# A change to a kernel

A Trainium2 kernel in raw Bass. Each change is traced through the code before it is run; then its result is given, and at the end why.

## The inputs

From the reference program:

~~~python
D_MODEL = 1024
BATCH = 1
SEQ = 256
DEPTH = 2
DEC_BATCH = 8
DEC_SEQ = 8
PAST_LEN = 256
PAGE_SIZE = 128
N_RET_LAYERS = DEPTH // 2
N_MOBA_LAYERS = DEPTH - N_RET_LAYERS
RET_HEADS = 4
RET_DK = D_MODEL // RET_HEADS
RET_DV = 2 * RET_DK
RET_VW = RET_HEADS * RET_DV
RET_CHUNK = 128
ROPE_BASE = 10000.0
MOBA_HEADS = 8
MOBA_HD = D_MODEL // MOBA_HEADS
MOBA_W = MOBA_HEADS * MOBA_HD
MOBA_BLOCK = 256
MOBA_TOPK = 3
MOBA_Q_BLOCK = 64
REL_BUCKETS = 32
REL_MAX_DIST = 128
EPS = 1e-6
kernel_name = "yoco_retention_moba_step"
_drawn_inputs = setup_inputs
def setup_inputs(seed: int = 0) -> dict:
    key = jax.random.key(seed)
    ks = jax.random.split(key, 20)
    n_pages = PAST_LEN // PAGE_SIZE
    n_used = DEC_BATCH * n_pages
    n_phys = n_used + n_used // 4
    def nrm(k, shape, scale):
        return jax.random.normal(k, shape, jnp.float32) * scale
    def gain(k, shape):
        return 1.0 + 0.02 * jax.random.normal(k, shape, jnp.float32)
    ret_in_w = 2 * RET_HEADS * RET_DK + 2 * RET_VW
    return {
        "x_prompt": nrm(ks[0], (BATCH, SEQ, D_MODEL), 1.0),
        "x_sample": nrm(ks[1], (DEC_BATCH, DEC_SEQ, D_MODEL), 1.0),
        "state_ret": nrm(ks[2], (N_RET_LAYERS, DEC_BATCH, RET_HEADS, RET_DK, RET_DV), RET_DK ** -0.5),
        "cache_k": nrm(ks[3], (n_phys, PAGE_SIZE, MOBA_HEADS, MOBA_HD), 1.0),
        "cache_v": nrm(ks[4], (n_phys, PAGE_SIZE, MOBA_HEADS, MOBA_HD), 1.0),
        "page_table": jax.random.permutation(ks[5], n_phys)[:n_used].reshape(DEC_BATCH, n_pages).astype(jnp.int32),
        "ret_norm_w": gain(ks[6], (N_RET_LAYERS, D_MODEL)),
        "ret_w_in": nrm(ks[7], (N_RET_LAYERS, D_MODEL, ret_in_w), D_MODEL ** -0.5),
        "ret_gn_w": gain(ks[8], (N_RET_LAYERS, RET_HEADS, RET_DV)),
        "ret_w_out": nrm(ks[9], (N_RET_LAYERS, RET_VW, D_MODEL), RET_VW ** -0.5),
        "kv_norm_w": gain(ks[10], (D_MODEL,)),
        "w_kv": nrm(ks[11], (D_MODEL, 2 * MOBA_W), D_MODEL ** -0.5),
        "k_norm_w": gain(ks[12], (MOBA_HD,)),
        "moba_norm_w": gain(ks[13], (N_MOBA_LAYERS, D_MODEL)),
        "moba_w_in": nrm(ks[14], (N_MOBA_LAYERS, D_MODEL, 2 * MOBA_W), D_MODEL ** -0.5),
        "q_norm_w": gain(ks[15], (N_MOBA_LAYERS, MOBA_HD)),
        "moba_w_out": nrm(ks[16], (N_MOBA_LAYERS, MOBA_W, D_MODEL), MOBA_W ** -0.5),
        "rel_bias": nrm(ks[17], (REL_BUCKETS, MOBA_HEADS), 0.5),
    }
def setup_inputs(seed=0):
    import zlib
    import numpy as np
    out = dict(_drawn_inputs(seed))
    spreads = {}
    factors = {'ret_gn_w': 5.472,
     'kv_norm_w': 2.907,
     'k_norm_w': 3.073,
     'moba_norm_w': 8.0,
     'q_norm_w': 8.0}
    for name, (base, spread) in spreads.items():
        noise = np.random.default_rng([zlib.crc32(name.encode()), seed]).standard_normal(out[name].shape)
        drawn = base * np.exp(spread * noise) if base else spread * noise
        out[name] = __import__('jax').numpy.asarray(drawn.astype(out[name].dtype))
    for name, factor in factors.items():
        out[name] = (out[name] * factor).astype(out[name].dtype)
    return out
~~~

## The kernel

This version passes the check below. Parts that the changes do not touch are left out, as marked.

~~~python
import math
from contextlib import ExitStack
import numpy as np
import concourse.bass as bass
from concourse import mybir
F32 = mybir.dt.float32
F32R = mybir.dt.float32r
I32 = mybir.dt.int32
ALU = mybir.AluOpType
ACT = mybir.ActivationFunctionType
AX = mybir.AxisListType
P = 128
D = 1024
KT = D // P
TP, TS = 256, 64
T = TP + TS
NSEQ, NEW = 8, 8
RH, DK, DV = 4, 256, 512
MH, HD = 8, 128
PAST, PAGE = 256, 128
NPG = PAST // PAGE
# ... lines 22 to 25 left out
RAW = 3
NST = 8
NCP = 4
FAR = PAST + NEW - 1
LINE = 392
TOK = [(0, P), (P, P), (TP, TS)]
# ... lines 32 to 38 left out
C_KDP = C_QD + RH * TS
# ... lines 40 to 43 left out
def shape_constants():
    half = DK // 2
# ... lines 46 to 49 left out
    scale = DK ** -0.5
# ... lines 51 to 56 left out
    same = (t[:, None] // NEW == t[None, :] // NEW) & (t[None, :] >= t[:, None])
    gap = np.maximum(t[None, :] - t[:, None], 0)
    c[:TS, C_DS:C_QD] = (np.where(same, 1, 0)[:, None, :] * np.exp(lg[None, :, None] * gap[:, None, :]) * scale).reshape(TS, -1)
    c[:, C_QD:C_KDP] = np.exp((t % NEW + 1)[None, :] * lg[:, None]).reshape(1, -1)
    for tile in range(2):
# ... lines 62 to 68 stand in the diff
    n = np.maximum(dist, 1).astype(np.float32)
    big = exact + (np.log(n / np.float32(exact)) / np.float32(math.log(MAX_DIST / exact))
                   * np.float32(BUCKETS - exact)).astype(np.int32)
# ... lines 72 to 79 stand in the diff
    return (3, 3, 3, 4, 3, 4)[n]
def tile_order(kind, a, b):
    return (2, 0, 1) if (kind, a, b) == ("mo", 1, 1) else tuple(range(TILES[kind]))
def make_schedule():
    chunks, steps, use, used = [], [], {}, [0] * 8
    def fill(bank, *key):
        use[(*key, bank)] = used[bank]
        used[bank] += 1
    tiles, tile_bank = [0], {}
    def chunk(kind, a, b, gaps):
# ... lines 90 to 97 left out
        for i in tile_order(kind, a, b):
            if i in starts:
                steps.append(("WS", c + 1, starts[i]))
            if whole == c and paired:
                at = tile_bank[c, i]
            else:
                at = tile_bank[whole, i] = tiles[0] % 3
# ... lines 105 to 120 left out
    banks = {"RP": (3,), "KT": (3, 4), "SC": (5,), "OP": (6, 7), "SF": (3, 4), "FX": (5,), "XC": (), "UP": (6, 7, 3, 4), "NA": (), "SS": (5,), "SR": (), "SG": (), "SM": (),
             "GNA": (), "US": (), "SH": (), "BT": (6,), "NORM": (7,), "QS": (), "QSS": (7,), "QR": (), "KP": (), "KS": (),
             "KX": (6, 7), "SN": (4,), "MB": (), "SE": (), "SA": (), "SD": (), "SB": (), "PV": (), "YC": (), "YT": (5,), "PG": (), "YA": (), "YB": (),
             "A": (3,), "B": (4,), "C": (6,), "W": (), "SQ": (), "NS": (), "RMS": (), "MP": (), "ME": (), "NB": (),
             "ST": (), "PN": (), "QT": (7,), "XR": ()}
    def add(*s):
        for b in banks[s[0]]:
# ... lines 128 to 138 stand in the diff
            fill(xr_bank(s[1]), *s)
        if s == ("PV", 0):
            fill(7, "OSM")
# ... lines 142 to 164 left out
    for at, step in ((0, ("XC", 3, 0)), (0, ("XC", 3, 1)), (1, ("SH", 2)), (4, ("FX", 3)), (4, ("GNA", 3)), (5, ("SG", 3)),
                     (6, ("SS", 3)), (8, ("SR", 3)), (9, ("SM", 3)), (11, ("SH", 3)), (13, ("UP", 3, 0)), (16, ("UP", 3, 1)),
                     (19, ("UP", 3, 2)), (22, ("UP", 3, 3)), (24, ("US", 3))):
# ... lines 168 to 185 left out
    g = [(mid[n], end[n]) for n in range(MH)]
    for c in range(4):
        chunk("mq", c, 0, g[2 * c:2 * c + 2])
    g = [[] for _ in range(30)]
# ... lines 190 to 205 stand in the diff
    g[29] += [("SD", 0), ("SD", 1)]
    g = halves(g)
# ... lines 208 to 211 left out
    for n, at in enumerate((6, 6, 9, 9, 12, 12, 15, 15, 21, 21, 24, 24, 27, 27, 30, 30)):
# ... lines 213 to 220 left out
        for lag, kind in ((4, "A"), (7, "B"), (9, "C")):
# ... lines 222 to 225 left out
    for n, at in enumerate((27, 28, 30, 30, 31, 31)):
# ... lines 227 to 237 left out
def build(nc, a):
# ... lines 239 to 241 left out
    with ctx:
        def sb(name, shape, dt=F32, stack=ctx):
            return stack.enter_context(nc.sbuf_tensor(name, shape, dt))
        def sem(name):
            return ctx.enter_context(nc.semaphore(name))
# ... lines 247 to 255 left out
        scr = sb("scr", [P, KT, T], F32, shared)
# ... lines 257 to 264 left out
        ident, own = eye[:, 0:P], eye[:, P:P + 4]
        wcols = sb("wcols", [P, 48])
# ... lines 267 to 270 left out
        W_RET, W_KV, W_MOBA, W_GN, W_Q = 0, 8, 16, 24, 40
# ... lines 272 to 327 left out
        cache = mb("cache", [P, NCP, D])
        mkT = mb("mkT", [P, MH, T])
        mqT = mb("mqT", [P, MH, T])
        mvp = mb("mvp", [P, 2, D])
        mvs = mb("mvs", [P, D])
        rows = mb("rows", [P, 3, 512])
        ktc = mb("ktc", [P, 2, MH, P])
        tb = mb("tb", [P, MH, TP])
        bs = mb("bs", [P, 2, PAST + NEW])
        bn = mb("bn", [P, 4, TS])
# ... lines 338 to 350 stand in the diff
        key_sq = scr.ap().rearrange("p k t -> p (k t)")[:, 0:512]
        th = rows.ap().rearrange("p t e -> p (t e)").rearrange("p (s x) -> p s x", s=2)[:, :, 0:T]
# ... lines 353 to 355 left out
        rsq, nmxs, dens = small[:, 0:20], small[:, 20:24], small[:, 24:28]
# ... lines 357 to 359 left out
        bank = [ctx.enter_context(nc.psum_tensor(f"bank{i}", [P, 512], F32)) for i in range(8)]
# ... lines 361 to 363 left out
        scratch = nc.dram_tensor("bias_lines", (P, MH, LINE), F32, kind="Internal").ap()
# ... lines 365 to 371 left out
        bank_read = [sem(f"bank_read{i}") for i in range(8)]
# ... lines 373 to 395 left out
        act_steps, dve_steps, pool_steps = sem("act_steps"), sem("dve_steps"), sem("pool_steps")
        table_loaded, knw_loaded, pages_loaded = sem("table_loaded"), sem("knw_loaded"), sem("pages_loaded")
# ... lines 398 to 403 stand in the diff
        pv_done = sem("pv_done")
        key_sq_done, key_sum_done, kss_done = sem("key_sq_done"), sem("key_sum_done"), sem("kss_done")
        rows_stored, pair_half = sem("rows_stored"), sem("pair_half")
        sa_max, sa_exp, sa_done = sem("sa_max"), sem("sa_exp"), sem("sa_done")
# ... lines 408 to 410 left out
        q_done, gate_done, tanh_done = sem("q_done"), sem("gate_done"), sem("tanh_done")
        yf_done, yfs_done = sem("yf_done"), sem("yfs_done")
        stored = sem("stored")
        class Steps:
            def __init__(self, eng, s):
                self.eng, self.s, self.n = eng, s, 0
            def __call__(self, ins):
                ins.then_inc(self.s, 1)
                self.n += 1
            def wait(self):
                self.eng.wait_ge(self.s, self.n)
        def await_free(pe, b, *key):
            if use[(*key, b)]:
                pe.wait_ge(bank_read[b], use[(*key, b)])
        def await_full(eng, b, *key):
            eng.wait_ge(bank_full[b], use[(*key, b)] + 1)
        def await_read(eng, b, *key):
            eng.wait_ge(bank_read[b], use[(*key, b)] + 1)
        def await_lo(eng, c, n):
            if c == 0 and n == 3:
# ... lines 431 to 446 stand in the diff
        lo_parts = [s for s in steps if s[0] in ("YB", "PG")]
        def y_hi(*step):
# ... lines 449 to 451 left out
        def await_ret_over(eng):
            for s in range(RH * NSEQ - NST, RH * NSEQ):
                eng.wait_ge(st_stored[s % NST], 16 * (s // NST + 1))
            eng.wait_ge(fin_stored, 16 * RH)
            eng.wait_ge(y_lo_done, RH)
# ... lines 457 to 477 left out
        def chunk_source(c):
            kind, h, i = chunks[c]
            if kind in PAIRED:
                src, off = {"rv": (a["ret_w_in"][0], 2 * RH * DK), "mk": (a["w_kv"], 0), "mv": (a["w_kv"], D),
# ... lines 482 to 489 left out
            src, off = {"mq": (a["moba_w_in"][0], 0), "mg": (a["moba_w_in"][0], D)}[kind]
# ... lines 491 to 504 left out
        def _(sp):
            n_stored = [0]
            skew = MH * LINE - 1
# ... lines 508 to 510 left out
            def load_chunk(c):
# ... lines 512 to 516 left out
                to, src = chunk_view(w_raw, c, c % RAW), chunk_source(c)
                sp.dma_start(to, src).then_inc(w_loaded[c % RAW], 16)
            def load_state(s):
# ... lines 520 to 523 left out
                elif s < 3:
                    await_full(sp, KT - 1, "X", KT - 1)
# ... lines 526 to 533 left out
            def load_pair(pair):
                load_state(2 * pair)
                load_state(2 * pair + 1)
            def store_pair(pair):
# ... lines 538 to 552 stand in the diff
            sp.dma_start(st[:, 1, 0:D // 2], x_rows[1][:, 0:D // 2]).then_inc(x_loaded[1], 16)
            sp.dma_start(st[0:TS, 2, 0:D // 2], x_rows[2][:, 0:D // 2]).then_inc(x_loaded[2], 16)
            sp.dma_start(to[:, 2:4], src[:, 2:4]).then_inc(first_w_loaded, 16)
            sp.dma_start(st[:, 1, D // 2:D], x_rows[1][:, D // 2:D]).then_inc(x_rest[0], 16)
            sp.dma_start(st[0:TS, 2, D // 2:D], x_rows[2][:, D // 2:D]).then_inc(x_rest[1], 16)
            sp.dma_start(to[:, 0:2], src[:, 0:2]).then_inc(second_w_loaded, 16)
            sp.dma_start(to[:, 4:8], src[:, 4:8]).then_inc(w_loaded[0], 16)
# ... lines 560 to 566 left out
            for step in steps:
                kind = step[0]
                if kind == "CHUNK":
# ... lines 570 to 577 left out
                    if 6 <= c < 10:
                        if c == 6:
                            sp.wait_ge(line_stored, 16)
                        r0 = P // 4 * (c - 6)
# ... lines 582 to 621 left out
                elif kind == "UP":
                    pair = 4 * step[1] + step[2]
# ... lines 624 to 635 left out
                elif kind == "ME" and 1 <= step[1] <= NCP:
                    if step[1] == 1:
                        sp.wait_ge(pages_loaded, 16)
                        await_ret_over(sp)
                        sp.dma_start(knw[:, :], bass.AP(a["k_norm_w"].tensor, 0, [[0, P], [1, HD]])).then_inc(knw_loaded, 16)
                    load_page(step[1] - 1)
# ... lines 642 to 651 stand in the diff
                        load_page(n + 3)
                    if n == 10:
                        await_full(sp, 5, "QSS")
                        sp.dma_start(tb[:, :, :], bass.AP(scratch.tensor, FAR - P, [[skew, P], [LINE, MH], [1, TP]]))\
                            .then_inc(tb_loaded, 16)
                elif kind == "KX" and step[1] % 2 == 0:
                    p = step[1] // 2
                    for t, (c0, m) in enumerate(TOK):
                        await_read(sp, *tile_use("mk", 3 * p + t))
                        sp.dma_start(k_out[t][:, 512 * p:512 * p + 512], rows[0:m, t, :]).then_inc(rows_stored, 16)
# ... lines 662 to 680 left out
        def _(pe):
            def close(mm, b):
                mm.then_inc(bank_full[b], 1)
# ... lines 684 to 759 left out
            for step in steps:
# ... lines 761 to 861 left out
                elif kind == "UP":
                    h, pair = step[1:]
# ... lines 864 to 868 left out
                    for q in range(4):
                        rows_at = slice(32 * q, 32 * q + 32)
# ... lines 871 to 885 left out
                elif kind == "QS":
                    g = step[1]
                    pe.wait_ge(q_sq_done, 4 * g + 4)
                    if g == 0:
                        pe.wait_ge(wide_cleared, 1)
                        await_free(pe, 5, "QSS")
# ... lines 892 to 894 left out
                    if g:
# ... lines 896 to 898 left out
                        close(mm, 5)
                elif kind == "QT":
                    await_read(pe, 5, "QSS")
                    await_free(pe, 7, *step)
# ... lines 903 to 944 stand in the diff
                        key_columns(i, 1)
                    for i in range(2):
                        close(key_columns(i, 2), 6 + i)
                elif kind == "SN":
# ... lines 949 to 959 stand in the diff
                    pe.wait_ge(sa_done, pair + 1)
# ... lines 961 to 968 stand in the diff
                    if m == 0:
# ... lines 970 to 981 stand in the diff
                elif kind == "PN":
                    pe.wait_ge(pads_cleared, 1)
                    await_read(pe, sb_bank(3), "SB", 3)
# ... lines 985 to 991 left out
                elif kind == "YT":
                    await_free(pe, 5, *step)
# ... lines 994 to 1027 left out
        def _(act):
# ... lines 1029 to 1050 left out
            for step in steps:
# ... lines 1052 to 1083 left out
                elif kind == "ST":
# ... lines 1085 to 1089 left out
                    if n == 0:
                        act.wait_ge(sums_done, 2)
                        act.activation(rms[:, 0:2], rms[:, 0:2], ACT.Sqrt, bias=eps[:, 0:1], scale=1.0 / D).then_inc(roots_done, 1)
                        act.activation(rms[0:TS, 2:3], rms[0:TS, 2:3], ACT.Sqrt, bias=eps[0:TS, 0:1], scale=1.0 / D)\
                            .then_inc(roots_done, 1)
                    act.activation(xn_hi[:, ks_at, T:T + TS], xn_lo[:, ks_at, TP:T].bitcast(F32), ACT.Copy).then_inc(stack_done, 1)
                elif kind == "RP":
                    for kt in range(4, KT):
                        keep(kt)
                elif kind == "ME":
# ... lines 1100 to 1112 stand in the diff
                    done(act.activation(rms[:, 3:4], eps[:, 0:1], ACT.Sqrt))
                    flat = scr.ap().rearrange("p k t -> p (k t)")
                    act.wait_ge(x_loaded[0], 16)
                    done(act.activation(flat[:, 0:D], st[:, 0, :], ACT.Square, accum_out=rms[:, 0:1]))
                    act.wait_ge(wrow_turned, 1)
                    act.activation(wcols[:, 0:8], bank[3][:, 384:392], ACT.Copy).then_inc(wcols_done, 1)
                    act.wait_ge(x_loaded[1], 16)
                    done(act.activation(flat[:, D:D + D // 2], st[:, 1, 0:D // 2], ACT.Square, accum_out=rms[:, 1:2]))
                elif kind == "NORM":
                    def scaled(kt):
                        if kt < 2:
                            await_read(act, kt, "X", kt)
                        else:
                            await_full(act, kt, "X", kt)
                        src = xT[:, kt, :] if kt < 2 else bank[kt][:, 0:T]
                        act.activation(xn_hi[:, kt, 0:T], src, ACT.Copy,
                                       scale=wcols[:, W_RET + kt:W_RET + kt + 1]).then_inc(x_hi_done, 1)
# ... lines 1130 to 1155 left out
                elif kind == "TILE":
                    c, i, b = step[1:]
                    what, h, part = chunks[c]
                    if what in ("rq", "ro") and i == 1 and (what == "ro" or h) and part == 0 and (what == "rq" or h == 0):
                        last = h - 1 if what == "rq" else RH - 1
# ... lines 1161 to 1279 left out
                elif kind == "SH":
# ... lines 1281 to 1284 left out
                    act.activation(y_parts(h)[0], y_now(h), ACT.Copy).then_inc(y_hi_done, 1)
                elif kind == "MB":
                    await_ret_over(act)
                elif kind == "QR":
                    await_full(act, 5, "QSS")
                    act.activation(q_rows, bank[5][:, 0:TP + P], ACT.Copy).then_inc(bank_read[5], 1)
                elif kind == "QT":
                    await_full(act, 7, *step)
                    roots = rsq[:, 0:16].rearrange("p (i j t) -> p t j i", i=2, j=4)
                    for t in range(2):
                        act.activation(roots[:, t], bank[7][:, P * t:P * t + P].rearrange("p (j m) -> p j m", m=32)[:, :, 0:2],
                                       ACT.Sqrt, bias=eps[:, 1:2])
# ... lines 1297 to 1316 stand in the diff
                    b = sb_bank(p)
# ... lines 1318 to 1328 stand in the diff
                    await_full(act, xr_bank(n), *step)
                    act.wait_ge(pv_done, 13 + t)
                    act.activation(residual(n), bank[xr_bank(n)][0:m, :], ACT.Copy).then_inc(bank_read[xr_bank(n)], 1)
                elif kind == "YC":
                    await_full(act, 7, "OSM")
                    act.activation(ops, bank[7][:, :], ACT.Copy).then_inc(bank_read[7], 1)
                elif kind == "A":
                    h = step[1]
                    act.wait_ge(a_max, h + 1)
                    for n, cols in enumerate((slice(0, TP), slice(TP, TP + P))):
                        ins = act.activation(pp[:, h % 2, cols], pp[:, h % 2, cols], ACT.Exp, bias=nmx[:, h % 2, n:n + 1],
                                             accum_out=den[:, h % 2, n:n + 1])
                    ins.then_inc(a_exp, 1)
# ... lines 1342 to 1363 left out
        def _(dve):
# ... lines 1365 to 1396 left out
            for step in steps:
# ... lines 1398 to 1578 left out
                elif kind == "FX":
                    await_full(dve, 5, *step)
                    for g in range(2):
                        new = scr[:, 0:4, TP + TS // 2 * g:TP + TS // 2 * g + TS // 2].rearrange("p e (j t) -> p e j t", j=4)
                        out = bank[5][:, :].rearrange("p (e j x) -> p e j x", e=4, j=4)
                        ins = dve.tensor_copy(new, out[:, :, :, NEW * g:NEW * g + NEW])
# ... lines 1585 to 1606 left out
                elif kind == "SG":
# ... lines 1608 to 1610 left out
                    for e in range(4):
                        w = wcols[:, W_GN + 4 * h + e:W_GN + 4 * h + e + 1]
                        ins = dve.scalar_tensor_tensor(scr[:, e, :], scr[:, e, :], w, gs[:, e, :], ALU.mult, ALU.mult)
# ... lines 1614 to 1632 left out
                elif kind == "BT":
                    await_full(dve, 6, *step)
                    done(dve.memset(line[:, :], MASKED))
                    done.wait()
                    dve.tensor_copy(line[:, 0:FAR + 1], bank[6][0:MH, 0:FAR + 1]).then_inc(bank_read[6], 1)
                elif kind == "QT":
                    await_read(dve, 7, *step)
                    done(dve.reciprocal(rsq[:, :], rsq[:, :]))
# ... lines 1641 to 1691 stand in the diff
                    if h == 0:
                        dve.wait_ge(tb_loaded, 16)
# ... lines 1694 to 1697 left out
                    dve.scalar_tensor_tensor(pp[:, h % 2, TP:TP + P], bank[3][:, TP:TP + P], rsq[:, 2 * h:2 * h + 1],
                                             tb[:, h, P:TP], ALU.mult, ALU.add).then_inc(bank_read[3], 1)
                    await_read(dve, 3, *step)
                    dve.tensor_reduce(nmx[:, h % 2, 0:1], pp[:, h % 2, 0:TP], AX.X, ALU.max, negate=True)
                    dve.tensor_reduce(nmx[:, h % 2, 1:2], pp[:, h % 2, TP:TP + P], AX.X, ALU.max, negate=True).then_inc(a_max, 1)
                    dve.wait_ge(a_exp, h + 1)
                    done(dve.reciprocal(den[:, h % 2, :], den[:, h % 2, :]))
                    done.wait()
# ... lines 1706 to 1722 left out
                elif kind == "PG":
# ... lines 1724 to 1726 left out
                    for n in range(2):
                        at = slice(32 * n, 32 * n + 32)
                        ins = dve.scalar_tensor_tensor(yfs[:, hs, at], bank[5][:, TP * n:TP * n + TP].rearrange("p (h m) -> p h m", h=MH)[:, hs, :],
                                                       0.5, scr[:, hs, TP:T][:, :, at], ALU.mult, ALU.mult)
                    ins.then_inc(yfs_done, 1)
# ... lines 1732 to 1735 left out
        def _(pool):
# ... lines 1737 to 1740 left out
            done.wait()
            pool.memset(eps[:, 1:2], EPS * HD).then_inc(eps_done, 1)
            pool.wait_ge(eps_done, 1)
            pool.memset(s2_lo[TS:P, :].bitcast(F32), 0.0).then_inc(s2_lo_cleared, 1)
# ... lines 1745 to 1750 stand in the diff
            for step in steps:
                kind = step[0]
                if kind == "TILE" and chunks[step[1]][0] in ("rq", "rk") and step[2] == 1:
# ... lines 1754 to 1773 left out
                    ins = pool.tensor_tensor(dst[:, 1, :], x1, x2, ALU.add)
                    ins.then_inc(rot_done, 1)
                    pool.wait_ge(rot_done, 2 * h + qk + 1)
                elif kind == "KT":
# ... lines 1778 to 1782 left out
                    for d in range(2):
                        ins = pool.tensor_tensor(qz_at(d), qT[:, d, TP:T].rearrange("p (g j t) -> p g j t", g=2, j=4), dec,
                                                 ALU.mult)
                    ins.then_inc(qz_done, 1)
                elif kind == "SQ" and step[1] in (1, 3, 5):
                    kt = step[1]
                    pool.wait_ge(sq_done, RH + kt + 1)
                    for n in range(1, 3 if kt > 1 else 2):
                        if n == 2:
                            pool.wait_ge(pair_sum_done, kt - 1)
                        pool.tensor_tensor(scr[:, kt, :], scr[:, kt, :], scr[:, kt - n, :], ALU.add).then_inc(pair_sum_done, 1)
                elif kind == "MB":
                    await_ret_over(pool)
                    done(pool.memset(pick[:, :], 0.0))
                    done.wait()
                    pool.memset(pick[:, 1:2], 1.0)
# ... lines 1799 to 1809 stand in the diff
                        at = TS // 2 * (u // 2)
                        ins = pool.tensor_tensor(bn[:, u, at:at + TS // 2].rearrange("p (b t) -> p b t", b=4),
                                                 bs[:, u % 2, PAST:PAST + NEW].rearrange("p (o t) -> p o t", o=1)
                                                 .broadcast_to((P, 4, NEW)),
                                                 own.rearrange("p (b o) -> p b o", o=1).broadcast_to((P, 4, NEW)), ALU.add)
                    ins.then_inc(bn_done, 1)
# ... lines 1816 to 1834 left out
~~~

## The check

Each version is built for the chip and then run in the instruction-level simulator with its race detector on. The run must end, and the outputs must be finite and agree with the reference within bounds. A version can fail by a data race, a semaphore race, a deadlock, NaN or inf, wrong values, a read of memory that it has not written, or a refusal by the build. The simulator fills memory that was never written with NaN and refuses most reads of bytes that still belong to an earlier tile.

## Change 1, to the kernel above

~~~diff
--- before.py
+++ after.py
@@ -62,7 +62,8 @@
         tok = tile * P + np.arange(P)
         c[:, C_KDP + tile * RH:C_KDP + (tile + 1) * RH] = np.exp((TP - 1 - tok)[:, None] * lg[None, :]) * scale
     c[:TS, C_KDS:C_KDS + RH] = np.exp((NEW - 1 - t % NEW)[:, None] * lg[None, :]) * scale
-    own = np.arange(P)[:, None] % 32 // NEW == np.arange(4)[None, :]
+    r = np.arange(P)
+    own = (2 * (r // 32 % 2) + r // NEW % 2)[:, None] == np.arange(4)[None, :]
     eye = np.concatenate([np.eye(P), np.ones((P, P)), np.where(own, 0, MASKED)], axis=1)
     dist = FAR - np.arange(FAR + 1)
     exact = BUCKETS // 2
@@ -72,8 +73,10 @@
     bucket = np.where(dist < exact, dist, np.minimum(big, BUCKETS - 1))
     hot = (bucket[None, :] == np.arange(BUCKETS)[:, None])
     return c.astype(np.float32), eye.astype(np.float32), hot.astype(np.float32)
-def kp_banks(n):
-    return (6, 7) if n % 2 else (3, 4)
+PS_BANKS = (3, 4, 5, 6)
+def key_page(n):
+    q, s, pg = n // 4, n % 4 // 2, n % 2
+    return NPG * (4 * (q // 2) + 2 * s + q % 2) + pg
 def sb_bank(pair):
     return (6, 3, 5, 5)[pair]
 def xr_bank(n):
@@ -128,11 +131,9 @@
             fill(b, *s)
         if s[0] == "XC" and s[2] == 0:
             fill(5, "UR", s[1])
-        if s[0] == "KS" and s[1] % 4 == 0:
-            fill(5, "PS", s[1] // 4)
-        if s[0] == "KP":
-            for b in kp_banks(s[1]):
-                fill(b, *s)
+        if s[0] == "KS" and s[1] % 2 == 0:
+            for b in PS_BANKS:
+                fill(b, "PS", s[1] // 2)
         if s[0] == "SB":
             fill(sb_bank(s[1]), *s)
         if s[0] == "XR":
@@ -190,16 +191,14 @@
     g[0].append(("ME", 7))
     g[3] += [("QS", 1), ("QR",)]
     g[5].append(("QT",))
-    for n in range(8):
-        at = 2 + 3 * n
-        if n:
-            g[at].append(("KS", n - 1))
-        if n == 4:
-            g[at].append(("SE",))
-        g[at] += [("KP", 2 * n), ("KP", 2 * n + 1)]
-    g[16].append(("KX", 0))
-    g[18].append(("KX", 1))
-    g[26].append(("KS", 7))
+    for n, at in enumerate((0, 1, 2, 3, 6, 7, 8, 9, 12, 13, 14, 15, 18, 19, 20, 21)):
+        g[at].append(("KP", n))
+    for q, at in enumerate((5, 11, 17, 23)):
+        g[at].append(("KS", q))
+    g[12].append(("SE", 0))
+    g[24].append(("SE", 1))
+    g[14].append(("KX", 0))
+    g[16].append(("KX", 1))
     g[26].append(("KX", 2))
     g[27].append(("KX", 3))
     g[28] += [("SN",), ("SA", 0), ("SA", 1)]
@@ -338,13 +337,17 @@
         ps = mb("ps", [P, 2, T])
         ptn = mb("ptn", [P, 4, P])
         wide = mb("wide", [P, 16, P])
-        spread = wide.ap().rearrange("p n (b x) -> p n b x", x=32)[:, :, :, 0:NEW]
+        slots = wide.ap().rearrange("p n (b x) -> p n b x", x=32)
         flat_ktc = ktc.ap().rearrange("p s h k -> p s (h k)")
         pp = flat_ktc[:, 0, 0:2 * (TP + P)].rearrange("p (s k) -> p s k", s=2)
         pt = flat_ktc[:, 1, 0:2 * (TP + P)].rearrange("p (s k) -> p s k", s=2)
         yf = flat_ktc[:, :, 2 * (TP + P):D]
+        flat_scr = scr.ap().rearrange("p k t -> p (k t)")
+        ktc2 = flat_scr[:, DV:DV + 2 * D].rearrange("p (g x k) -> p g x k", g=2, k=P)
+        late_ps = flat_scr[:, 6 * T:8 * T].rearrange("p (s t) -> p s t", s=2)
+        own_q = mvp[:, :, D // 2:D].rearrange("p u (x) -> p u x")
         flat_sqs = mvp[:, 0, 0:4 * P]
-        sqs = flat_sqs.rearrange("p (g h m) -> p g h m", g=2, m=32)
+        sqs = flat_sqs.rearrange("p (g u h s x m) -> p g u h s x m", g=2, u=2, h=2, s=2, x=2)
         q_rows = mvp[:, 1, 0:TP + P]
         ops = ps.ap().rearrange("p s t -> p (s t)")[:, 0:4 * P]
         yfs = wide.ap().rearrange("p n k -> p (n k)")[:, 0:4 * P].rearrange("p (h i) -> p h i", h=MH)
@@ -398,6 +401,8 @@
         line_stored, lines_stored = sem("line_stored"), sem("lines_stored")
         bias_loaded, tb_loaded, bn_done = sem("bias_loaded"), sem("tb_loaded"), sem("bn_done")
         wide_cleared, pads_cleared = sem("wide_cleared"), sem("pads_cleared")
+        wide_filled, wide_reset, kt_done, own_q_done = sem("wide_filled"), sem("wide_reset"), sem("kt_done"), sem("own_q_done")
+        own_q_cleared = sem("own_q_cleared")
         q_sq_done = sem("q_sq_done")
         cache_loaded = [sem(f"cache_loaded{i}") for i in range(NCP)]
         ks_done = sem("ks_done")
@@ -431,16 +436,20 @@
                 eng.wait_ge(first_lo_done, 1)
             else:
                 eng.wait_ge(w_lo_done, 4 * c + n if c else (2, 1, 3)[n])
-        def await_ks(eng, n):
-            b = n // 2
-            if n < 0:
-                return
-            if b % 4 == 3:
-                await_full(eng, 5, "PS", b // 4)
+        def await_ks(eng, q):
+            if q % 2:
+                await_full(eng, PS_BANKS[-1], "PS", q // 2)
             else:
-                eng.wait_ge(ks_done, b + 1 - (b + 1) // 4)
+                eng.wait_ge(ks_done, q // 2 + 1)
         def window(n, bb):
             return wide[:, n, 24 * bb:24 * bb + 32]
+        def keys_turned(n):
+            at = ktc if n % 4 < 2 else ktc2
+            return at[:, n % 2, :, :]
+        def scores_at(p):
+            return ps[:, p, :] if p < 2 else late_ps[:, p - 2, :]
+        def page_loaded(n):
+            return 64 * (n // NCP + 1) if n < 16 else 64 * (16 // NCP) + 16 * ((n - 16) // NCP + 1)
         def x_pieces(c):
             return KT // 2 if chunks[c][0] in PAIRED else KT
         hi_parts = [s for s in steps if s[0] in ("YA", "PG")]
@@ -538,15 +547,20 @@
                 store_state(2 * pair)
                 store_state(2 * pair + 1)
             def load_page(n):
-                m, vals = n % 16, n >= 16
+                m, vals = (n - 16, True) if n >= 16 else (key_page(n), False)
                 if n >= 16 + NCP:
                     sp.wait_ge(pv_done, n - 15 - NCP)
                 elif n >= NCP:
-                    await_full(sp, kp_banks(n - NCP)[1], "KP", n - NCP)
+                    sp.wait_ge(kt_done, n - NCP + 1)
                 page = sp.value_load(pages[0:1, m:m + 1], min_val=0, max_val=a["cache_k"].shape[0] - 1)
-                src = a["cache_v"] if vals else a["cache_k"]
-                sp.dma_start(cache[:, n % NCP, :], src[bass.ds(page, 1)].rearrange("o p h d -> p (o h d)"))\
-                    .then_inc(cache_loaded[n % NCP], 16)
+                if vals:
+                    sp.dma_start(cache[:, n % NCP, :], a["cache_v"][bass.ds(page, 1)].rearrange("o p h d -> p (o h d)"))\
+                        .then_inc(cache_loaded[n % NCP], 16)
+                    return
+                src = a["cache_k"][bass.ds(page, 1)].rearrange("o (c i) h d -> i (o c) (h d)", i=32)
+                for g in range(4):
+                    sp.dma_start(cache[32 * g:32 * g + 32, n % NCP, :].rearrange("p (c x) -> p c x", c=4), src[:, :, 256 * g:256 * g + 256])\
+                        .then_inc(cache_loaded[n % NCP], 16)
             to, src = chunk_view(w_raw, 0, 0), chunk_source(0)
             sp.dma_start(st[:, 0, :], x_rows[0]).then_inc(x_loaded[0], 16)
             sp.dma_start(ident, a["c_eye"][:, 0:P]).then_inc(eye_loaded, 16)
@@ -642,10 +656,11 @@
                 elif kind == "ME" and step[1] == 5:
                     sp.wait_ge(lines_stored, 64)
                     for h in range(MH):
-                        r0 = 32 * (h % 4)
-                        sp.dma_start(bs[r0:r0 + 32, h // 4, :],
-                                     bass.AP(scratch.tensor, h * LINE + FAR - PAST, [[0, 4], [skew, NEW], [1, PAST + NEW]]))\
-                            .then_inc(bias_loaded, 16)
+                        for s in range(2):
+                            r0 = 64 * (h % 2) + 32 * s + 16 * (h // 2 % 2)
+                            sp.dma_start(bs[r0:r0 + 16, h // 4, :],
+                                         bass.AP(scratch.tensor, h * LINE + FAR - PAST, [[0, 2], [skew, NEW], [1, PAST + NEW]]))\
+                                .then_inc(bias_loaded, 16)
                 elif kind == "KP":
                     n = step[1]
                     if n:
@@ -903,42 +918,39 @@
                     for t in range(3):
                         mm = pe.transpose(bank[7][:, P * t:P * t + P], q_rows[:, P * t:P * t + P], ident)
                     close(mm, 7)
-                elif kind == "KP":
-                    n = step[1]
-                    pe.wait_ge(cache_loaded[n % NCP], 16 * (n // NCP + 1))
-                    for h in range(MH):
-                        b = kp_banks(n)[h // 4]
-                        if h % 4 == 0:
-                            await_free(pe, b, *step)
-                        mm = pe.transpose(bank[b][:, P * (h % 4):P * (h % 4) + P], cache[:, n % NCP, P * h:P * h + P], ident)
-                        if h % 4 == 3:
-                            close(mm, b)
                 elif kind == "KS":
-                    b = step[1]
-                    for n in range(2 * b, 2 * b + 2):
-                        for kp_bank in kp_banks(n):
-                            await_read(pe, kp_bank, "KP", n)
-                    if b % 4 == 0:
-                        await_free(pe, 5, "PS", b // 4)
-                    for half_at in range(2):
-                        for j in range(4):
-                            h = 4 * half_at + j
-                            mm = pe.matmul(bank[5][32 * j:32 * j + 32, PAST * half_at:PAST * half_at + PAST],
-                                           window(2 * h + b // 4, b % 4), ktc[:, :, h, :],
-                                           start=b % 4 == 0 and half_at == 0, stop=b % 4 == 3 and half_at == 1,
-                                           skip_group_check=True)
-                    if b % 4 == 3:
-                        close(mm, 5)
+                    q = step[1]
+                    pe.wait_ge(kt_done, 4 * q + 4)
+                    pe.wait_ge(wide_filled, MH)
+                    if q % 2 == 0:
+                        for b in PS_BANKS:
+                            await_free(pe, b, "PS", q // 2)
+                    last = {}
+                    for e in range(4):
+                        for s in range(2):
+                            at = 32 * (2 * s + q % 2) - NEW * (q % 2)
+                            for h in range(2):
+                                for g in range(4):
+                                    rows_at, c0 = slice(32 * g, 32 * g + 32), 32 * (2 * h + s)
+                                    keys_of = (ktc, ktc2)[s][rows_at, :, 4 * h + e, :]
+                                    last[g] = pe.matmul(bank[PS_BANKS[g]][c0:c0 + 32, 0:PAST], wide[rows_at, 8 * h + 2 * e + q // 2, at:at + 32],
+                                                        keys_of, start=q % 2 == 0 and e == 0, stop=q % 2 == 1 and e == 3,
+                                                        skip_group_check=True)
+                    if q % 2:
+                        for g in range(4):
+                            close(last[g], PS_BANKS[g])
                     else:
-                        mm.then_inc(ks_done, 1)
+                        last[3].then_inc(ks_done, 1)
                 elif kind == "KX":
                     c = step[1]
                     for t in range(3):
                         await_read(pe, *tile_use("mk", 3 * (c // 2) + t))
                     def key_columns(i, t):
-                        c0, m = TOK[t]
+                        c0 = TOK[t][0]
                         at = 256 * (c % 2) + P * i
-                        return pe.transpose(bank[6 + i][:, c0:c0 + m], rows[0:m, t, at:at + P], ident[0:m, 0:m])
+                        return pe.transpose(bank[6 + i][:, c0:c0 + P], rows[:, t, at:at + P], ident)
+                    if c == 0:
+                        pe.wait_ge(pads_cleared, 1)
                     for i in range(2):
                         await_free(pe, 6 + i, *step)
                         key_columns(i, 0)
@@ -949,11 +961,14 @@
                     await_free(pe, 4, *step)
                     await_read(pe, 6, "KX", 3)
                     await_read(pe, 7, "KX", 3)
+                    pe.wait_ge(own_q_done, 2)
                     for u in range(4):
-                        for j in range(4):
-                            h, c0 = 4 * (u % 2) + j, TP + 32 * (u // 2)
-                            mm = pe.matmul(bank[4][32 * j:32 * j + 32, TS * u:TS * u + TS], mqT[:, h, c0:c0 + 32], mkT[:, h, TP:T],
-                                           start=True, stop=True)
+                        for x in range(2):
+                            for j in range(4):
+                                h, s = 4 * (u % 2) + 2 * x + j // 2, j % 2
+                                at = P * (h % 4) + TS * (u // 2) + 32 * s
+                                mm = pe.matmul(bank[4][32 * j:32 * j + 32, TS * u:TS * u + TS], own_q[:, u % 2, at:at + 32], mkT[:, h, TP:T],
+                                               start=x == 0, stop=x == 1, skip_group_check=True)
                     close(mm, 4)
                 elif kind == "SB":
                     pair = step[1]
@@ -961,8 +976,8 @@
                     b = sb_bank(pair)
                     await_free(pe, b, *step)
                     for pg in range(2):
-                        pe.transpose(bank[b][:, P * pg:P * pg + P], ps[:, pair % 2, P * pg:P * pg + P], ident)
-                    close(pe.transpose(bank[b][0:TS, PAST:PAST + P], ps[:, pair % 2, PAST:T], ident), b)
+                        pe.transpose(bank[b][:, P * pg:P * pg + P], scores_at(pair)[:, P * pg:P * pg + P], ident)
+                    close(pe.transpose(bank[b][0:TS, PAST:PAST + P], scores_at(pair)[:, PAST:T], ident), b)
                 elif kind == "PV":
                     m = step[1]
                     b, pg = m // 2, m % 2
@@ -970,12 +985,12 @@
                         await_free(pe, 7, "OSM")
                     if m % 8 == 0:
                         await_read(pe, sb_bank(2 * (m // 8) + 1), "SB", 2 * (m // 8) + 1)
-                    pe.wait_ge(cache_loaded[(16 + m) % NCP], 16 * ((16 + m) // NCP + 1))
+                    pe.wait_ge(cache_loaded[(16 + m) % NCP], page_loaded(16 + m))
                     for half_at in range(2):
                         u = 2 * (b // 4) + half_at
                         for j in range(4):
                             h = 4 * half_at + j
-                            mm = pe.matmul(bank[7][32 * j:32 * j + 32, P * u:P * u + P], window(8 * half_at + 4 * pg + j, b % 4),
+                            mm = pe.matmul(bank[7][32 * j:32 * j + 32, P * u:P * u + P], window(8 * half_at + 4 * (j // 2) + 2 * pg + j % 2, b % 4),
                                            cache[:, (16 + m) % NCP, P * h:P * h + P], start=m == 0 and half_at == 0, stop=False,
                                            skip_group_check=True)
                     mm.then_inc(pv_done, 1)
@@ -1100,13 +1115,9 @@
                     head = step[1]
                     await_read(act, *tile_use("mq", head))
                     act.activation(tb[:, head, :], ps[:, head % 2, 0:TP], ACT.Square)
-                    act.activation(sqs[:, :, head, :], ps[:, head % 2, TP:T].rearrange("p (g m) -> p g m", g=2), ACT.Square)\
+                    act.activation(sqs[:, :, head // 4, head % 2, :, head // 2 % 2, :],
+                                   ps[:, head % 2, TP:T].rearrange("p (g s m) -> p g s m", g=2, s=2), ACT.Square)\
                         .then_inc(q_sq_done, 1)
-                    if head == 0:
-                        act.wait_ge(wide_cleared, 1)
-                    act.activation(spread[:, 2 * head:2 * head + 2, :, :],
-                                   ps[:, head % 2, TP:T].rearrange("p (g b t) -> p g b t", g=2, t=NEW), ACT.Copy,
-                                   scale=wcols[:, W_Q:W_Q + 1])
                     act.activation(mqT[:, head, :], ps[:, head % 2, :], ACT.Copy, scale=wcols[:, W_Q:W_Q + 1])\
                         .then_inc(q_done, 1)
                 elif kind == "X":
@@ -1297,20 +1308,13 @@
                     ins = act.activation(rsq[:, 16:20], bank[7][:, TP:TP + P].rearrange("p (j m) -> p j m", m=32)[:, :, 0],
                                          ACT.Sqrt, bias=eps[:, 1:2])
                     ins.then_inc(bank_read[7], 1)
-                elif kind == "KP":
-                    n = step[1]
-                    b = kp_banks(n)[1]
-                    await_full(act, b, *step)
-                    await_ks(act, n - 2)
-                    act.activation(ktc[:, n % 2, 4:8, :], bank[b][:, :].rearrange("p (h k) -> p h k", h=4), ACT.Copy)\
-                        .then_inc(bank_read[b], 1)
                 elif kind == "KX":
                     await_full(act, 7, *step)
                     act.activation(mkT[:, 2 * step[1] + 1, :], bank[7][:, 0:T], ACT.Copy).then_inc(bank_read[7], 1)
                 elif kind == "SA":
                     p = step[1]
                     act.wait_ge(sa_max, p + 1)
-                    act.activation(ps[:, p % 2, :], ps[:, p % 2, :], ACT.Exp, bias=nmxs[:, p:p + 1],
+                    act.activation(scores_at(p), scores_at(p), ACT.Exp, bias=nmxs[:, p:p + 1],
                                    accum_out=dens[:, p:p + 1]).then_inc(sa_exp, 1)
                 elif kind == "SB":
                     p = step[1]
@@ -1318,11 +1322,13 @@
                     await_full(act, b, *step)
                     if p == 0:
                         act.wait_ge(pads_cleared, 1)
+                        act.wait_ge(wide_reset, 2)
                     if p == 2:
                         act.wait_ge(pv_done, 8)
-                    act.activation(spread[:, 8 * (p % 2):8 * (p % 2) + 8, :, :],
-                                   bank[b][:, 0:PAST].rearrange("p (n b t) -> p n b t", b=4, t=NEW), ACT.Copy)
-                    act.activation(ptn[0:TS, p, :], bank[b][0:TS, PAST:PAST + P], ACT.Copy).then_inc(bank_read[b], 1)
+                    act.activation(wide[:, 8 * (p % 2):8 * (p % 2) + 8, :].rearrange("p (x y) (s m k) -> p x (y s) m k", x=2, s=2, m=2)[:, :, :, :, 0:NEW],
+                                   bank[b][:, 0:PAST].rearrange("p (y s x m t) -> p x (y s) m t", y=4, s=2, x=2, t=NEW), ACT.Copy)
+                    act.activation(ptn[0:TS, p, :].rearrange("p (x y m) -> p x y m", x=2, y=4),
+                                   bank[b][0:TS, PAST:PAST + P].rearrange("p (y x m) -> p x y m", x=2, y=4), ACT.Copy).then_inc(bank_read[b], 1)
                 elif kind == "XR":
                     n = step[1]
                     t, m = n // 2, TOK[n // 2][1]
@@ -1641,51 +1647,51 @@
                     done.wait()
                 elif kind == "KP":
                     n = step[1]
-                    b = kp_banks(n)[0]
-                    await_full(dve, b, *step)
-                    await_ks(dve, n - 2)
-                    dve.tensor_copy(ktc[:, n % 2, 0:4, :], bank[b][:, :].rearrange("p (h k) -> p h k", h=4))\
-                        .then_inc(bank_read[b], 1)
+                    dve.wait_ge(cache_loaded[n % NCP], page_loaded(n))
+                    if n >= 4:
+                        await_ks(dve, n // 4 - 1)
+                    dve.transpose(keys_turned(n), cache[:, n % NCP, :].rearrange("p (c x j) -> p x c j", c=4, j=32)).then_inc(kt_done, 1)
                 elif kind == "KX":
                     await_full(dve, 6, *step)
                     dve.tensor_copy(mkT[:, 2 * step[1], :], bank[6][:, 0:T]).then_inc(bank_read[6], 1)
                 elif kind == "SE":
-                    await_full(dve, 5, "PS", 0)
-                    dve.wait_ge(bias_loaded, 16 * MH)
-                    for u in range(2):
-                        ins = dve.scalar_tensor_tensor(ps[:, u, 0:PAST], bank[5][:, PAST * u:PAST * u + PAST],
-                                                       rsq[:, 16 + u:17 + u], bs[:, u, 0:PAST], ALU.mult, ALU.add)
-                    ins.then_inc(bank_read[5], 1)
+                    half = step[1]
+                    dve.wait_ge(bias_loaded, 32 * MH)
+                    for b in PS_BANKS:
+                        await_full(dve, b, "PS", half)
+                    for x in range(2):
+                        for u in range(2):
+                            b, p = PS_BANKS[2 * u + x], 2 * half + u
+                            to = scores_at(p)[:, 0:PAST]
+                            dve.scalar_tensor_tensor(to, bank[b][:, 0:PAST], rsq[:, 16 + p:17 + p], to if x else bs[:, u, 0:PAST],
+                                                     ALU.mult, ALU.add).then_inc(bank_read[b], 1)
+                        if x == 0:
+                            await_read(dve, PS_BANKS[0], "PS", half)
+                            await_read(dve, PS_BANKS[2], "PS", half)
                 elif kind == "SA":
                     p = step[1]
                     r = rsq[:, 16 + p:17 + p]
                     if p == 0:
                         dve.wait_ge(bn_done, 1)
                         await_full(dve, 4, "SN")
-                    if p >= 2:
-                        await_full(dve, sb_bank(p - 2), "SB", p - 2)
-                        await_full(dve, 5, "PS", 1)
-                        at = PAST * (p - 2)
-                        ins = dve.scalar_tensor_tensor(ps[:, p % 2, 0:PAST], bank[5][:, at:at + PAST], r, bs[:, p % 2, 0:PAST],
-                                                       ALU.mult, ALU.add)
-                        if p == 3:
-                            ins.then_inc(bank_read[5], 1)
-                    ins = dve.scalar_tensor_tensor(ps[:, p % 2, PAST:T], bank[4][:, TS * p:TS * p + TS], r, bn[:, p, :],
+                    ins = dve.scalar_tensor_tensor(scores_at(p)[:, PAST:T], bank[4][:, TS * p:TS * p + TS], r, bn[:, p, :],
                                                    ALU.mult, ALU.add)
                     if p == 3:
                         ins.then_inc(bank_read[4], 1)
                         await_read(dve, 4, "SN")
-                        await_read(dve, 5, "PS", 1)
                     else:
                         done(ins)
                         done.wait()
-                    dve.tensor_reduce(nmxs[:, p:p + 1], ps[:, p % 2, :], AX.X, ALU.max, negate=True).then_inc(sa_max, 1)
+                    if p % 2 == 0:
+                        for x in range(2):
+                            await_read(dve, PS_BANKS[2 * x + 1], "PS", p // 2)
+                    dve.tensor_reduce(nmxs[:, p:p + 1], scores_at(p), AX.X, ALU.max, negate=True).then_inc(sa_max, 1)
                 elif kind == "SD":
                     p = step[1]
                     dve.wait_ge(sa_exp, p + 1)
                     done(dve.reciprocal(dens[:, p:p + 1], dens[:, p:p + 1]))
                     done.wait()
-                    dve.tensor_scalar(ps[:, p % 2, :], ps[:, p % 2, :], dens[:, p:p + 1], None, ALU.mult).then_inc(sa_done, 1)
+                    dve.tensor_scalar(scores_at(p), scores_at(p), dens[:, p:p + 1], None, ALU.mult).then_inc(sa_done, 1)
                 elif kind == "A":
                     h = step[1]
                     await_full(dve, 3, *step)
@@ -1745,6 +1751,17 @@
             pool.wait_ge(s2_lo_cleared, 1)
             cos, sin = cst[:, C_COS:C_COS + T], cst[:, C_SIN:C_SIN + T]
             part = slice(3 * CW // 4, CW)
+            def spread_queries(h):
+                g, x = h // 2, h // 2 % 2
+                pool.wait_ge(q_done, h + 1)
+                for e in range(4):
+                    done.wait()
+                    ins = pool.tensor_copy(slots[32 * g:32 * g + 32, 8 * (h % 2) + 2 * e:8 * (h % 2) + 2 * e + 2, :, 16 * x:16 * x + NEW],
+                                           mqT[32 * e:32 * e + 32, h, TP:T].rearrange("p (n b t) -> p n b t", n=2, t=NEW))
+                    if e < 3:
+                        done(ins)
+                ins.then_inc(wide_filled, 1)
+                pool.wait_ge(wide_filled, h + 1)
             pool.wait_ge(w_hi_done, 4)
             pool.tensor_tensor(w_lo[:, 0, part], w_raw[:, 0, part], w_hi[:, 0, part].bitcast(F32), ALU.subtract)\
                 .then_inc(first_lo_done, 1)
@@ -1799,11 +1816,28 @@
                     pool.memset(wide[:, :, :], 0.0).then_inc(wide_cleared, 1)
                     pool.wait_ge(wide_cleared, 1)
                     pool.memset(mvs[TS:P, :], 0.0)
+                    pool.memset(rows[TS:P, 2, :], 0.0)
                     pool.memset(ptn[TS:P, :, :], 0.0).then_inc(pads_cleared, 1)
                     pool.wait_ge(pads_cleared, 1)
                     done(pool.memset(bn[:, :, :], MASKED))
-                elif kind == "ME" and step[1] == MH - 1:
-                    pool.wait_ge(bias_loaded, 16 * MH)
+                elif kind == "ME" and step[1] < MH - 1:
+                    spread_queries(step[1])
+                elif kind == "KS" and step[1] == 3:
+                    await_ks(pool, 3)
+                    pool.wait_ge(bn_done, 1)
+                    for n, g in enumerate((1, 3)):
+                        if n:
+                            pool.wait_ge(wide_reset, 1)
+                        pool.memset(slots[32 * g:32 * g + 32, :, :, 16:16 + NEW], 0.0).then_inc(wide_reset, 1)
+                elif kind == "ME":
+                    spread_queries(step[1])
+                    pool.memset(own_q, 0.0).then_inc(own_q_cleared, 1)
+                    pool.wait_ge(own_q_cleared, 1)
+                    for x in range(2):
+                        pool.tensor_copy(own_q.rearrange("p u (x h n k) -> p x u h n k", x=2, h=2, n=4)[:, x, :, :, :, 16 * x:16 * x + 16],
+                                         mqT[:, :, TP:T].rearrange("p (u x h) (n k) -> p x u h n k", u=2, x=2, n=4)[:, x, :, :, :, :])\
+                            .then_inc(own_q_done, 1)
+                    pool.wait_ge(bias_loaded, 32 * MH)
                     pool.wait_ge(own_loaded, 16)
                     done.wait()
                     for u in range(4):
~~~

### Trace

1. Hunks in order.
- `own`: new row-to-sequence mask.
- `kp_banks` gives way to `PS_BANKS = (3, 4, 5, 6)` and `key_page`.
- `add`: "PS" fills four banks at KS 0 and 2; KP fills none.
- Schedule: KP 0–15, KS 0–3, SE 0/1 and KX 0/1 move.
- Views: `slots`; `ktc2` and `late_ps` in `scr`; `own_q` in `mvp`; `sqs` reshaped.
- Five new semaphores.
- `await_ks`, `keys_turned`, `scores_at`, `page_loaded`.
- `load_page`: four DMAs per key page.
- Bias: 16 DMAs.
- PE: KP removed, KS row-tiled, KX full width, SN from `own_q`, SB and PV re-indexed.
- ACT: ME drops the spread, KP removed, SA uses `scores_at`, SB gets new patterns.
- DVE: KP becomes `dve.transpose`; SE, SA, SD change.
- Pool: `spread_queries`, memsets of `rows`, `slots`, `own_q`.

2. Cache counts. A key page posts 4×16. Slot 0 takes n = 0, 4, 8, 12: `page_loaded` gives 64, 128, 192, 256. n = 16 gives 256 + 16 = 272, n = 31 gives 256 + 64 = 320. Can a later load fill an earlier wait? Load n ≥ 4 follows `sp.wait_ge(kt_done, n - NCP + 1)`, posted by the transpose of page n−4, which itself waited for the full count. n = 16 waits `kt_done` 13, the transpose of page 12. Both the count and the slot reuse hold. `bias_loaded` totals 16×16 = 256 = `32 * MH`.

3. Aliases in `scr` (2560 floats per partition). `ktc2` is [512, 2560), `late_ps` is [1920, 2560), `key_sq` is [0, 512). `late_ps` overlaps `ktc2`. Its first write is SE 1, after `await_full(dve, b, "PS", half)` for all four banks, closed by the last KS 3 matmuls that read `ktc2`. The Trainium skill, "TensorE: Matmul & The Clock Gate", states that matmuls complete in program order, so that closes it. Some earlier readers of `scr` are left out; the first `ktc2` write (KP 2) waits only on `cache_loaded`.

4. Key buffers. KP 4 overwrites `ktc[:, 0]` after `await_ks(dve, 0)`: `ks_done` ≥ 1. KP 8 waits `await_full(6, "PS", 0)`, closed at KS 1; KP 12 waits `ks_done` ≥ 2 from KS 2. KS q waits `kt_done` 4q+4. Layout: partition 32g+i holds key 32c+i, columns 256g onward; x = 4h+e selects head 2g+h, dims 32e..32e+31. After the 32×32 block transpose, `keys_of` at rows 32g holds those dims against 256 keys. `wide` slot `8 * h + 2 * e + q // 2` holds head 2g+h, dims block e, as `spread_queries` writes it. Operands agree.

5. KS output rows. `key_page` picks local sequence b = 2s + q%2. For q even the window at 64s places queries at row 16x, x = g%2; for q odd `at` = 32b − 8 places them at 8 + 16x. Its leading 8 columns are slot columns 24..31, zero from the memset. Row = 64h + 32s + 16x + 8(q%2) + t. `own` gives 2·(r//32%2) + r//8%2 = 2s + q%2, and `r0` = 64(h%2) + 32s + 16(h//2%2) matches. Each row tile g has its own bank; each quadrant `c0` has one `start=True`, at e = 0 of even q. SE sums banks 2u and 2u+1, each zero on the other's rows, and posts one `bank_read` per fill. KS 2 (g17) frees against SE 0 (g12). No fault in the accumulation.

6. SE 0 writes `ps[:, 0:2]`, which ACT reads in ME 7 (g0). SE 0 waits KS 1, which waited `wide_filled` 8, posted after `q_done` 8. Ordered through that chain.

7. `own_q` first write. The pool's ME branch for head 7 runs `pool.memset(own_q, 0.0)` on `mvp[:, :, 512:1024]`. `flat_sqs` is `mvp[:, 0, 0:512]`, `q_rows` is `mvp[:, 1, 0:384]`: disjoint, so QS and QR do not collide with it. `mvp` otherwise holds prompt values, 2×1024 wide; the memset and copies follow `q_done` 8 only.

8. `own_q` last read. SN (g28) reads it after `pe.wait_ge(own_q_done, 2)`. Does a value tile land in `mvp[:, :, 512:]` before SN? The "mv" tile evacuation and its place in the schedule are left out. The old aliases used only the lower halves, dead by QT at g5, which suggests the first pair of "mv" may run inside these gaps; the upper half comes from a later pair. An evacuation issued after SN waits on a bank that PE fills after SN's matmuls, which orders it. The printed lines show no failure.

9. SN accumulation. For each u and quadrant j, x = 0 starts and x = 1 adds. The order is all four j for x = 0, then x = 1, and quadrants are independent; u+1's start clears bits only after u has finished. `at` = 128(h%4) + 64(u//2) + 32s, with data at 16x: rows 32j + 16x + 8m + t, j = 2(h%2) + s. Same layout as step 5.

10. KX. `rows[:, t, ...]` now reads 128 partitions for t = 2, output `bank[:, 256:384]`. Partitions 64..127 are set by `pool.memset(rows[TS:P, 2, :], 0.0)` before `pads_cleared`, awaited at c = 0. The increment sits on the later `ptn` memset over the same partitions, the same cores. `th` aliases `rows` flat [0,320) and [768,1088), reaching into t = 2 columns 0..63; its writers are left out. The extra columns 320..383 are never copied.

11. `wide` reuse for PV. `spread_queries` wrote columns 16..23 of each slot for g = 1, 3. The pool clears them after `await_ks(pool, 3)`; SB 0 waits `wide_reset` 2. SB writes columns 0..7 of slot 8(p%2) + 4x + 2(y//2...) : checked, y = 2pg + h, slot = 4x + y, b = 2s + m. PV uses 4(j//2) + 2pg + j%2 with head 4·half + j = 4·half + 2x + h. They match. `ptn` columns become 64x + 32h + 16s + 8m + t = 32j + 8b + t, the old order.

12. `spread_queries` waits. The old `act.wait_ge(wide_cleared, 1)` goes, but the pool itself waits `wide_cleared` in MB. Copies are chained by `done.wait()` and `wide_filled`.

13. Operand legality. The SB copy into `wide` has dims p, x, (y s), m, k: four free dimensions on ACT, as has its PSUM source. The `own_q` copy has p, u, h, n, k: four on the pool. The Trainium skill, "SBUF — State Buffer", describes a 4-D layout of step and count pairs beside a channel count; it gives no limit for each instruction. The (y s) merge is uniform: out y 128, s 64; in y 64, s 32. The pool copy moves partitions 32e to 32g; for these and for a transpose with a strided 3-D source the Trainium skill does not say more. DVE transposes 32×32 blocks SBUF to SBUF, which is the use here. Row tile 96 is a legal position.

14. Deadlock. The pool's ME 7 needs `q_done` 8 from ACT, which no longer waits on the pool there. KP 0–3 in g0–g3 need loads issued at ME 1–4. Bank 5 is refilled by KS 0 (g5) after QR (g3). No cycle appears.

15. Weighing. Counts, layouts and PSUM groups close. No fault is certain. Open risks are a builder limit on the four-free-dimension patterns, then the aliases of steps 3, 8 and 10 with unseen writers. The riskiest printed access, `late_ps` over `ktc2`, is closed by `await_full(dve, b, "PS", half)`. The forecast is a pass.

Verdict before the run: it passes the check (chance of passing: 55 in 100).

### Result

The version passed the check. It also gave the right result on a Trainium2 chip.

## Why change 1 passed

A near version failed with a data race:

~~~text
RaceCondition: Serialization hazard (Pool instruction with Q7 core 2 writing SBUF partitions 32-47 then Pool instruction with Q7 core 0 writing SBUF partitions 32-47): the earlier instruction is Pool instruction #122 and engine Pool is only synchronized with Pool instructions through #116 when the current instruction issues; two Q7 cores both reading, or both writing, the same 16 SBUF partitions at the same time can corrupt data and hang the Pool engine (seen on trn2 hardware). Make the Pool engine wait for the earlier instruction's completion before it issues the current one.
Earlier instruction:
[cut]
~~~

From that version to this one:

~~~diff
--- before.py
+++ after.py
@@ -1825,5 +1825,8 @@
                 elif kind == "KS" and step[1] == 3:
                     await_ks(pool, 3)
-                    for g in (1, 3):
+                    pool.wait_ge(bn_done, 1)
+                    for n, g in enumerate((1, 3)):
+                        if n:
+                            pool.wait_ge(wide_reset, 1)
                         pool.memset(slots[32 * g:32 * g + 32, :, :, 16:16 + NEW], 0.0).then_inc(wide_reset, 1)
                 elif kind == "ME":
~~~

The riskiest place was the set of new GpSimd writes whose operands start away from partition 0. The Trainium skill, "GPSIMD Engine Reference", states that consecutive Pool instructions are no barrier between the eight Q7 cores. The message adds a rule: two cores both reading, or both writing, the same 16 partitions at once can corrupt data and hang the Pool engine. It also names core 0 as a writer of partitions 32-47.

In the near version the first `pool.memset(slots[32 * g:32 * g + 32, ...])`, g = 1, partitions 32-63, followed only `await_ks(pool, 3)`. That is a wait on PE. The earlier Pool write, #122, by core 2, is likely one of the 128-partition `pool.tensor_tensor(bn[:, u, ...])` instructions; the message is cut before naming it. The bytes differ (`bn` against `wide`), yet the partitions coincide.

`pool.wait_ge(bn_done, 1)` makes the Pool wait for the increment on the last `bn` write. `pool.wait_ge(wide_reset, 1)` separates the two memsets; either wait alone is not run. The same discipline protects `spread_queries`, with `done.wait()` before each copy and `pool.wait_ge(wide_filled, h + 1)` after. The chip run was right as well.

The trace in hindsight. The trace missed the risk that decided the near version. Step 11 orders the `slots` memsets by `await_ks(pool, 3)` alone and never mentions `pool.wait_ge(bn_done, 1)` or the `wide_reset` wait between them. Step 12 notes the pool chaining, without the cross-core rule. Steps 2, 4, 5, 9 and 11 carry the counts and layouts, and these recount. One clause of step 2 is too broad: only loads 4 to 19 follow `kt_done`, while loads from n = 20 follow `sp.wait_ge(pv_done, n - 15 - NCP)`, so the slot reuse still holds.

Steps 3, 8 and 10 rested on left-out lines, and step 8 guessed at the "mv" schedule. The result settles those aliases, the patterns of step 13 as they are written here, the partition-shifting pool copy and the strided `dve.transpose` source.

To carry over. When a change adds a GpSimd write on a partition range that does not start at 0, check that it waits for the completion of every earlier Pool instruction in which a different Q7 core writes the same 16 partitions, even when the tensors differ. A wait on another engine does not by itself give that order.
